# A change to a kernel

A Trainium2 kernel in raw Bass. Each change is traced through the code before it is run; then its result is given, and at the end why.

## The inputs

From the reference program:

~~~python
D_MODEL = 1024
BATCH = 1
SEQ = 256
DEPTH = 1
N_MEM = 256
EPS = 1e-6
GLA_HEADS = 4
GLA_DK = D_MODEL // (2 * GLA_HEADS)
GLA_DV = D_MODEL // GLA_HEADS
GLA_RANK = 16
GLA_GATE_NORM = 16.0
GLA_CHUNK = 64
DSA_HEADS = 8
DSA_KV_HEADS = 2
DSA_HD = D_MODEL // DSA_HEADS
IDX_HEADS = 8
IDX_DIM = 64
TOPK_MAX = 256
Q_BLOCK = 128
REL_BUCKETS = 32
REL_MAX_DIST = 128
X_HEADS = 4
X_HD = D_MODEL // X_HEADS
N_BRANCH = 3
SPLIT_SIZES = (
    GLA_HEADS * GLA_DK,
    GLA_HEADS * GLA_DK,
    GLA_HEADS * GLA_DV,
    GLA_RANK,
    GLA_HEADS * GLA_DV,
    DSA_HEADS * DSA_HD,
    DSA_KV_HEADS * DSA_HD,
    DSA_KV_HEADS * DSA_HD,
    IDX_HEADS * IDX_DIM,
    IDX_DIM,
    IDX_HEADS,
    DSA_HEADS * DSA_HD,
    X_HEADS * X_HD,
    X_HEADS * X_HD,
    N_BRANCH * D_MODEL,
)
W_IN_COLS = 11352
NORM_EPS = 1e-6
GDN_HEADS = 4
GDN_HEAD_DIM = 128
GDN_WIDTH = GDN_HEADS * GDN_HEAD_DIM
GDN_CONV = 4
GDN_CHUNK = 64
NSA_HEADS = 8
NSA_KV_GROUPS = 2
NSA_HEAD_DIM = 64
def setup_inputs(seed=0):
    out = dict(first_inputs(seed))
    for name, value in second_inputs(seed + 1).items():
        if name != "x":
            out[name + "_2"] = value
    return out
def setup_inputs(seed=0):
    import zlib
    import numpy as np
    out = dict(_drawn_inputs(seed))
    spreads = {}
    factors = {'g_mem': 8.0,
     'mix_norm_gain_2': 6.759,
     'gdn_out_norm_gain_2': 8.0,
     'cmp_pos_k_2': 64.0,
     'cmp_pos_v_2': 64.0,
     'ffn_norm_gain_2': 16.561,
     'b_gla_a': 4.151,
     'g_gla': 3.576}
    for name, (base, spread) in spreads.items():
        noise = np.random.default_rng([zlib.crc32(name.encode()), seed]).standard_normal(out[name].shape)
        drawn = base * np.exp(spread * noise) if base else spread * noise
        out[name] = jnp.asarray(drawn.astype(out[name].dtype))
    for name, factor in factors.items():
        out[name] = (out[name] * factor).astype(out[name].dtype)
    return out
~~~

## The kernel

This version passes the check below. Parts that the changes do not touch are left out, as marked.

~~~python
import math
from contextlib import ExitStack
import numpy as np
import concourse.bass as bass
from concourse import mybir
D = 1024
S = 256
KT = D // 128
TT = S // 128
H1, DK, DV, RANK = 4, 128, 256, 16
CH = 64
NCH = S // CH
# ... lines 13 to 21 left out
FT = FFN // 128
# ... lines 23 to 34 left out
    at = 0
# ... lines 36 to 45 left out
    def put(name, value, rows=128):
        at, width = CONST[name]
# ... lines 48 to 102 left out
def build(nc, A, consts, out):
# ... lines 104 to 108 left out
    mm = nc.tensor.matmul
# ... lines 110 to 114 left out
    with ctx:
# ... lines 116 to 141 left out
        prob_at, probT_at, tnh_at = region(3 * 512), region(3 * 512), region(2 * 512)
# ... lines 143 to 182 left out
        def flat(off, n, rows=128):
            assert off + n <= ARENA
            return arena[0:rows, off:off + n]
# ... lines 186 to 194 left out
        ident = const("ident")
# ... lines 196 to 209 left out
        sumsq, rstd, neg_max, p_sum, p_inv, var = (stat[:, 16 * i:16 * i + 16] for i in range(6))
        decay1 = stat[:, 96:112]
        prob, probT = tiled(prob_at, 3, 512), tiled(probT_at, 3, 512)
        nprobT = [flat(probT_at + 384 * i, 384) for i in range(4)]
# ... lines 214 to 218 left out
        state = (flat(xq_at, 1024), flat(xq_at + 1024, 1024), flat(mk_at + 1024, 1024))
        k_d = tiled(mk_at, 4, S)
        kt_tok, expo_last = tiled(mv_at, 8, 128), flat(mv_at + 1024, 1024)
        gq, gk = tiled(gq_at, 4, S), tiled(gk_at, 4, S)
        toep = tiled(gq_at, DH, 256)
        gv = tiled(gv_at, TT, D)
# ... lines 225 to 237 left out
        attT = tiled(relu_at, 8, 128)
# ... lines 239 to 241 left out
        raw, cv, ns = tiled(raw_at, 12, S + 3), tiled(cv_at, 12, S), tiled(ns_at, 8, S)
        v_tok, z2 = tiled(v_tok_at, TT, S), tiled(z2_at, 4, S)
# ... lines 244 to 247 left out
        pcT = flat(xres_at, 8 * S, 16)
# ... lines 249 to 261 left out
        kcT, vcn = flat(kcT_at, 16), flat(vcn_at, 128, 16)
# ... lines 263 to 269 left out
        def piece(w, c0, n, at=0, k0=0, k1=None):
# ... lines 271 to 321 left out
        for j in range(FT // 2):
            for half in range(2):
                k0 = 4 * half
                unit(f"gu{j}{'ab'[half]}", piece(gu, 256 * j, 256, 0, k0, k0 + 4),
                     piece(gu, FFN + 256 * j, 256, 256, k0, k0 + 4), width=512)
        for c in range(2):
            for q, k0 in enumerate(range(0, FT, 4)):
# ... lines 329 to 343 left out
        def full(name):
            n = turns[name]
            return bank_full[n % 8], n // 8 + 1
        def read(name):
            n = turns[name]
            return bank_read[n % 8], n // 8 + 1
        def bank_of(name):
            return banks[turns[name] % 8]
        merge_slots = [(kind, b, c) for c in range(2) for b in (0, 2) for kind in ("sg", "bo")]
        merge_slots += [(kind, 1, c) for c in range(2) for kind in ("sg", "bo")]
        def index_heads(t, j):
# ... lines 355 to 360 stand in the diff
            loads = [0] * NSLOT
            def open_bank(name):
                n = len(turns)
                turns[name] = n
                if n >= 8:
                    pe.wait_ge(bank_read[n % 8], n // 8)
                return banks[n % 8]
            def done(name, ins):
                ins.then_inc(full(name)[0], 1)
                splits_by[name] = len(splits)
# ... lines 371 to 536 left out
            for j in range(2):
                bank = open_bank(f"ax{j}")
                for hh in range(2):
                    h = 2 * j + hh
                    ins = mm(bank[:, 256 * hh:256 * hh + 256], w_up[:, 128 * h:128 * h + 128], gaT,
# ... lines 542 to 555 left out
            for j in range(TT):
                bank = open_bank(f"at{j}")
                for h in range(H1):
                    ins = mm(bank[:, 128 * h:128 * h + 128], k_d[:, h, 128 * j:128 * j + 128],
                             gq[:, h, 128 * j:128 * j + 128], start=True, stop=True)
                done(f"at{j}", ins)
            pe.wait_ge(signal("gla_kt"), 1)
            for j in range(TT):
                bank = open_bank(f"kt{j}")
                for h in range(H1):
                    ins = nc.tensor.transpose(bank[:, 128 * h:128 * h + 128], gk[:, h, 128 * j:128 * j + 128], ident)
# ... lines 567 to 598 stand in the diff
            for h in range(H1):
                pe.wait_ge(*read(f"og{h}"))
                bank = open_bank(f"yt{h}")
                for c in range(2):
                    for t in range(TT):
                        at = 256 * h + 128 * c
                        ins = nc.tensor.transpose(bank[:, 256 * c + 128 * t:256 * c + 128 * t + 128],
                                                  g_out[:, t, at:at + 128], ident)
                done(f"yt{h}", ins)
            def causal_logits(name, qT, kT_, r):
# ... lines 609 to 618 stand in the diff
                for hh in range(2):
                    h = 2 * j + hh
                    g = h // 4
                    pe.wait_ge(*read(f"dp{h}"))
                    o = bank[:, 256 * hh:256 * hh + 256]
                    mm(o, dv[:, 0, 128 * g:128 * g + 128], probT[:, h % 3, 0:256], start=True, stop=True)
                    ins = mm(o[:, 128:256], dv[:, 1, 128 * g:128 * g + 128], probT[:, h % 3, 256:384],
                             start=False, stop=True, skip_group_check=True)
# ... lines 627 to 630 left out
            def transpose_wide(tag, src, columns):
                for j in columns:
                    pe.wait_ge(signal(f"rows_{tag}"), j // 2 + 1)
                    bank = open_bank(f"T{tag}{j}")
                    for kk in range(2):
                        for t in range(TT):
                            k = 2 * j + kk
                            ins = nc.tensor.transpose(bank[:, 256 * kk + 128 * t:256 * kk + 128 * t + 128],
                                                      src[:, t, 128 * k:128 * k + 128], ident)
# ... lines 640 to 646 stand in the diff
                if s < DH:
                    causal_logits(f"dl{s}", dq[:, s, :], dk[:, s // 4, :], (0, 128))
                if kind == "bo":
                    branch_ready(b, 2 if b == 1 else 4)
# ... lines 651 to 670 left out
            for q in range(2):
                for i in range(KT):
                    s = slice(4 * q, 4 * q + 4)
# ... lines 674 to 677 left out
            for t in range(TT):
                s = slice(128 * t, 128 * t + 128)
# ... lines 680 to 744 left out
            for kv in range(2):
                pe.wait_ge(*read(f"sh{kv}"))
                for j in range(16):
                    ins = mm(bank[:, 32 * kv:32 * kv + 30], w[kv][:, j, :], cblk[kv][:, j, :], start=j == 0, stop=j == 15)
            done("hid", ins)
            unit_used["w1k"] = unit_used["w1v"] = full("hid")
            pe.wait_ge(*read("rb3"))
            for t in range(TT):
                bank = open_bank(f"kk{t}")
                for h in range(4):
                    ins = nc.tensor.transpose(bank[:, 128 * h:128 * h + 128], cv[:, 4 + h, 128 * t:128 * t + 128], ident)
                done(f"kk{t}", ins)
            for t in range(TT):
                bank = open_bank(f"vt{t}")
                for h in range(4):
                    ins = nc.tensor.transpose(bank[:, 128 * h:128 * h + 128], cv[:, 8 + h, 128 * t:128 * t + 128], ident)
                done(f"vt{t}", ins)
            for name, a in (("kg", 4), ("qg", 0)):
                for t in range(TT):
                    bank = open_bank(f"{name}{t}")
                    for h in range(4):
                        ins = mm(bank[:, 128 * h:128 * h + 128], cv[:, 4 + h, 128 * t:128 * t + 128],
# ... lines 767 to 771 left out
            for g in range(2):
                mm(bank[64 * g:64 * g + 64, 0:15], w2k, hid[:, 15 * g:15 * g + 15], start=True, stop=True)
            for g in range(2):
                ins = mm(bank[0:15, 64 + 64 * g:128 + 64 * g], hid[:, 32 + 15 * g:47 + 15 * g], w2v, start=True, stop=True)
# ... lines 776 to 788 stand in the diff
                for h in range(4):
                    ins = nc.tensor.transpose(bank[:, 128 * h:128 * h + 128], nAm[0][:, 4 * t + h, :], ident)
                done(f"t0{t}", ins)
            def level(n):
                pe.wait_ge(signal("level_mask"), n + 1)
                for t in range(TT):
                    pe.wait_ge(*read(f"{'t0' if n == 1 else 'xt' + str(n - 1)}{t}"))
                    bank = open_bank(f"lz{n}{t}")
                    for h in range(4):
                        ins = mm(bank[:, 128 * h:128 * h + 128], nAm[n % 2][:, 4 * t + h, :], TmT[:, 4 * t + h, :],
                                 start=True, stop=True)
                    done(f"lz{n}{t}", ins)
            def level_end(n):
                for t in range(TT):
                    pe.wait_ge(*read(f"lz{n}{t}"))
                    if n < 5:
                        bank = open_bank(f"xx{n}{t}")
                        for h in range(4):
                            ins = mm(bank[:, 128 * h:128 * h + 128], zst[:, 4 * t + h, :], Tm[:, 4 * t + h, :],
                                     start=True, stop=True)
                        done(f"xx{n}{t}", ins)
                    bank = open_bank(f"xt{n}{t}")
                    for h in range(4):
# ... lines 812 to 837 stand in the diff
            wide_tokens("ma0", h_parts)
            level_end(1)
            pe.wait_ge(signal("cprob"), 1)
            for j in range(4):
                bank = open_bank(f"cp{j}")
                for hh in range(2):
                    for t in range(TT):
                        ins = nc.tensor.transpose(bank[0:15, 256 * hh + 128 * t:256 * hh + 128 * t + 128],
                                                  pc[:, t, 16 * (2 * j + hh):16 * (2 * j + hh) + 15], ident)
# ... lines 847 to 857 left out
            nsa_logits(0)
            nsa_logits(1)
            level_end(5)
            for t in range(TT):
                pe.wait_ge(*read(f"xt5{t}"))
                bank = open_bank(f"u{t}")
                for h in range(4):
                    ins = mm(bank[:, 128 * h:128 * h + 128], TmT[:, 4 * t + h, :], vb[:, 4 * t + h, :], start=True, stop=True)
                done(f"u{t}", ins)
                bank = open_bank(f"wt{t}")
                for h in range(4):
                    ins = mm(bank[:, 128 * h:128 * h + 128], kbe[:, 4 * t + h, :], TmT[:, 4 * t + h, :], start=True, stop=True)
                done(f"wt{t}", ins)
            def gdn_chunk(c):
                t, r = c // 2, 64 * (c % 2)
                if c > 0:
# ... lines 874 to 876 left out
                    for h in range(4):
                        ins = mm(bank[r:r + 64, 128 * h:128 * h + 128], wT[:, 4 * t + h, r:r + 64],
                                 gstate[c - 1][:, 128 * h:128 * h + 128], start=True, stop=True)
                    done(f"ws{c}", ins)
            def gdn_state(c):
                t, r = c // 2, 64 * (c % 2)
                pe.wait_ge(*((signal("v_new"), 1) if c == 0 else read(f"ws{c}")))
                bank = open_bank(f"gs{c}")
                for h in range(4):
                    ins = mm(bank[:, 128 * h:128 * h + 128], kdt[r:r + 64, 4 * t + h, :], v_new[r:r + 64, 4 * t + h, :],
# ... lines 887 to 894 stand in the diff
            nsa_step(0)
            gdn_state(0)
            nsa_step(1)
# ... lines 898 to 910 left out
            for t in range(TT):
                bank = open_bank(f"gd{t}")
                for h in range(4):
                    o = bank[:, 128 * h:128 * h + 128]
                    mm(o, qkT[:, 4 * t + h, :], v_new[:, 4 * t + h, :], start=True, stop=True)
                    for c in (2 * t, 2 * t + 1):
                        if c > 0:
                            r = 64 * (c % 2)
                            ins = mm(o[r:r + 64, :], egc[:, h, 64 * c:64 * c + 64],
                                     gstate[c - 1][:, 128 * h:128 * h + 128], start=False, stop=True,
                                     skip_group_check=True)
# ... lines 922 to 925 left out
            for j in range(2):
                bank = open_bank(f"gt{j}")
                for hh in range(2):
# ... lines 929 to 962 left out
            for c in range(2):
                for t in range(TT):
                    open_bank(f"wd{c}{t}")
                for q, k0 in enumerate(range(0, FT, 4)):
                    k1 = min(k0 + 4, FT)
                    if c == 0:
                        if q == 1:
                            ffn_transposes(FT // 2 - 1)
                        pe.wait_ge(*read(f"fT{k1 // 2 - 1}"))
# ... lines 972 to 980 left out
        def _(sp):
            for t in range(TT):
                sp.dma_start(xres[:, t, :], A["x"][0, 128 * t:128 * t + 128, :]).then_inc(signal(f"x_in{t}"), 16)
            sp.dma_start(ident, consts[:, 0:128]).then_inc(signal("ident_in"), 16)
            for i, name in enumerate(order):
# ... lines 986 to 1019 left out
                if name == "zd3":
                    sp.wait_ge(*full("og3"))
                    sp.wait_ge(*full("kt1"))
# ... lines 1023 to 1026 left out
                if name == "sg11b":
                    sp.wait_ge(*full("do3"))
# ... lines 1029 to 1037 left out
                if name == "w2o0a":
                    sp.wait_ge(*full("no3"))
# ... lines 1040 to 1063 left out
        def _(sc):
# ... lines 1065 to 1071 left out
            def squares(tag, src, col, t, wait):
                sc.wait_ge(*wait)
                act(probT[:, 0:2, :].rearrange("p a b -> p (a b)"), src[:, t, :], ACT.Square,
                    accum_out=sumsq[:, col + t:col + t + 1]).then_inc(signal(f"sumsq_{tag}"), 1)
# ... lines 1076 to 1088 left out
            def bank_ready(name):
                highs(splits_by[name] + 2)
                sc.wait_ge(*full(name))
            def bank_reader(name):
                return bank_read[turns[name] % 8]
            def copy(name, dst, src=None, scale=None, inc=None):
                bank_ready(name)
                src = bank_of(name)[:, :] if src is None else src
                act(dst, src, ACT.Copy, scale=1.0 if scale is None else scale).then_inc(inc or bank_reader(name), 1)
            def high_of_transposed(tag, hi):
                for j in range(4):
                    sc.wait_ge(*full(f"T{tag}{j}"))
                    for kk in range(2):
                        k = 2 * j + kk
                        ins = act(hi[:, k, :], bank_of(f"T{tag}{j}")[:, 256 * kk:256 * kk + 256], ACT.Copy,
                                  scale=gain[tag][:, k:k + 1])
# ... lines 1105 to 1112 left out
            def tanh(user, src, bank=None, wait=None, inc=None, n=512):
# ... lines 1114 to 1121 left out
                act(tnh[:, i % 2, 0:n], src, ACT.Tanh, scale=0.5).then_inc(inc or signal("tanh_done"), 1)
# ... lines 1123 to 1155 left out
            def cross_exp(h):
                highs(splits_by[f"xl{h}"] + 2)
                sc.wait_ge(signal("xmax"), h + 1)
                if h == 3:
                    sc.wait_ge(*full("xp0"))
                for t in range(TT):
                    ins = act(prob[:, h % 3, 256 * t:256 * t + 256], bank_of(f"xl{h}")[:, 256 * t:256 * t + 256],
                              ACT.Exp, bias=neg_max[:, 2 * h + t:2 * h + t + 1], scale=256 ** -0.5,
                              accum_out=p_sum[:, 2 * h + t:2 * h + t + 1])
                ins.then_inc(bank_reader(f"xl{h}"), 1)
            def cross_copy(h):
                if h == 3:
                    sc.wait_ge(*full("xo0"))
# ... lines 1169 to 1180 left out
            sc.wait_ge(*full("xl3"))
# ... lines 1182 to 1189 left out
            act(expo, expo, ACT.Ln, bias=1.0).then_inc(signal("gate_ln"), 1)
# ... lines 1191 to 1194 left out
            act(cumlog, expo, ACT.Exp, scale=1 / 16).then_inc(signal("gate_exp"), 1)
            act(k_d, expo, ACT.Exp, scale=-1 / 16).then_inc(signal("gate_exp"), 1)
            act(decay1.rearrange("p (h c) -> p h c", h=4),
                expo.rearrange("p h (c t) -> p h c t", t=CH)[:, :, :, CH - 1], ACT.Exp, scale=1 / 16)
            copy_wide("gv1", gv, 1)
            highs(splits_by["gv11"] + 2)
            sc.wait_ge(signal("gate_diff"), 1)
            act(expo_last, expo_last, ACT.Exp, scale=1 / 16).then_inc(signal("gate_exp"), 1)
# ... lines 1203 to 1206 left out
            for j in range(TT):
                copy(f"kt{j}", kt_tok[:, 4 * j:4 * j + 4, :].rearrange("p a b -> p (a b)"))
            for j in range(4):
                bank_tanh(f"zg{j}")
            for h in range(H1):
                bank_ready(f"og{h}")
                for t in range(TT):
                    ins = act(probT[:, 2, 0:256], bank_of(f"og{h}")[:, 256 * t:256 * t + 256], ACT.Square,
                              accum_out=sumsq[:, 8 + 2 * h + t:9 + 2 * h + t])
# ... lines 1216 to 1228 left out
                sc.wait_ge(*read(f"yt{j}"))
                branch_high(0, j, zg)
            def causal_exp(pre, i):
# ... lines 1232 to 1239 stand in the diff
                    bank_ready(f"T{tag}{j}")
                    act(pair(hi, j), bank_of(f"T{tag}{j}")[:, :], ACT.Copy, scale=0.5).then_inc(signal(f"high_{tag}"), 1)
            for s, (kind, b, c) in enumerate(merge_slots):
                if s < DH:
                    causal_exp("d", s)
# ... lines 1245 to 1251 left out
                if 1 <= s <= DH:
                    i = s - 1
                    if i >= 3:
                        sc.wait_ge(*full(f"do{(i - 3) // 2}"))
                    sc.wait_ge(*full(f"dp{i}"))
                    act(probT[:, i % 3, 0:384], bank_of(f"dp{i}")[:, 0:384], ACT.Copy).then_inc(bank_reader(f"dp{i}"), 1)
# ... lines 1258 to 1276 left out
            act(row_beta, bank_of("ba")[0:4, 0:256], ACT.Tanh, scale=0.5).then_inc(signal("beta_tanh"), 1)
# ... lines 1278 to 1280 left out
            act(row_b, row_b, ACT.Ln, bias=1.0).then_inc(signal("alpha_ln"), 1)
# ... lines 1282 to 1286 left out
            act(row_b, row_gc, ACT.Exp).then_inc(signal("row_exp"), 1)
            act(row_last, row_last, ACT.Exp).then_inc(signal("row_exp"), 1)
# ... lines 1289 to 1301 left out
            for j in range(4):
                act(pair(sq, j), pair(cv, j), ACT.Square, scale=0.5).then_inc(signal("squares"), 1)
            for j in range(2):
                bank_tanh(f"z{j}")
            for j in range(2):
                bank_ready(f"gb{j}")
                act(pair(egc, j), bank_of(f"gb{j}")[:, :], ACT.Exp).then_inc(signal("egc"), 1)
# ... lines 1309 to 1311 left out
            act(pc[:, :, 0:30], hb, ACT.Tanh, scale=0.5).then_inc(signal("hid_tanh"), 1)
            sc.wait_ge(signal("d_min"), 1)
            act(qkT, qkT, ACT.Exp).then_inc(signal("d_exp"), 1)
            act(nA, nA, ACT.Exp, scale=-1.0).then_inc(signal("d_exp"), 1)
            bank_ready("kcv")
            act(kcT[:, 0:15], bank_of("kcv")[:, 0:15], ACT.Copy, scale=0.5)
            act(vcn[0:15, :], bank_of("kcv")[0:15, 64:192], ACT.Copy, scale=0.5).then_inc(bank_read[turns["kcv"] % 8], 1)
            sc.wait_ge(signal("cmax"), 1)
            pcv = pc.rearrange("p t (h n) -> p (t h) n", n=16)[:, :, 0:15]
            act(pcv, pcv, ACT.Exp).then_inc(signal("cexp"), 1)
# ... lines 1322 to 1324 left out
            def merge_gate(name):
                dst, c = (ma, mb)[name[1] == "b"], int(name[2])
                for t in range(TT):
                    title = f"{name}{t}"
                    bank_ready(title)
                    act(dst[:, t, 512 * c:512 * c + 512], bank_of(title)[:, :], ACT.Tanh, scale=0.5)\
                        .then_inc(bank_reader(title), 1)
            def nsa_copy(i):
                if i >= 4:
                    sc.wait_ge(*full(f"no{(i - 4) // 4}"))
                copy(f"np{i}", nprobT[i % 4], bank_of(f"np{i}")[:, 0:384])
            level_copy(1)
            merge_gate("ma0")
            for j in range(4):
                copy(f"cp{j}", pcT[0:15, 512 * j:512 * j + 512], bank_of(f"cp{j}")[0:15, :])
            level_copy(2)
            merge_gate("ma1")
            level_copy(3)
            merge_gate("mb0")
# ... lines 1344 to 1359 stand in the diff
                if i == 6:
                    for t in range(TT):
                        bank_ready(f"gd{t}")
                        for h in range(4):
                            ins = act(tnh[:, 0, 0:128], bank_of(f"gd{t}")[:, 128 * h:128 * h + 128], ACT.Square,
                                      accum_out=sumsq[:, 8 + 4 * t + h:9 + 4 * t + h])
# ... lines 1366 to 1371 stand in the diff
            high_of_rows("2", m2_hi, range(4))
            highs(splits_by["w2o11"] + 2)
            for t in range(TT):
# ... lines 1375 to 1389 left out
        def _(gp):
            step = stepper(gp, "pool_step")
            step(gp.memset(mhalf, -0.5))
            def rsqrt_mean(tag, col, n, width, count=1):
                gp.wait_ge(signal(f"sumsq_{tag}"), count)
                step(nc.gpsimd.tensor_scalar(var[:, col:col + n], sumsq[:, col:col + n], 1 / width, EPS, ALU.mult, ALU.add))
# ... lines 1396 to 1402 left out
            gp.memset(attT, 0.0).then_inc(signal("att_zero"), 1)
            for h in range(H1):
# ... lines 1405 to 1424 left out
            for i, (name, a, n) in enumerate((("r0", 0, 2), ("r1", 2, 1), ("r2", 4, 2), ("r3", 6, 2))):
                gp.wait_ge(*full(name))
                cosb = const("cos").unsqueeze(1).broadcast_to([128, n, S])
                nc.gpsimd.tensor_tensor(ns[:, a:a + n, :], ns[:, a:a + n, :], cosb, ALU.mult).then_inc(signal("rope_cos"), 1)
# ... lines 1429 to 1434 left out
            def level_mask(n):
                if n >= 2:
                    gp.wait_ge(*full(f"lz{n - 2}1" if n > 2 else "t01"))
# ... lines 1438 to 1454 left out
        def _(ve):
# ... lines 1456 to 1472 left out
            def bank_ready(name):
                lows(splits_by[name] + 2)
                ve.wait_ge(*full(name))
# ... lines 1476 to 1499 left out
            def twice_silu(name, dst):
# ... lines 1501 to 1504 left out
                stt(dst, tnh[:, i % 2, :], 1.0, bank_of(name)[:, :], ALU.add, ALU.mult).then_inc(reader(name), 1)
            ve.wait_ge(*full("par0"))
# ... lines 1507 to 1573 left out
            tt_(pen, pen, diag3, ALU.add).then_inc(signal("pen_ready"), 1)
# ... lines 1575 to 1622 left out
            for c in range(NCH - 1):
                for j in range(2):
                    bank_ready(f"kv{c}{j}")
                    for hh in range(2):
                        h = 2 * j + hh
                        s = slice(256 * h, 256 * h + 256)
                        src = bank_of(f"kv{c}{j}")[:, 256 * hh:256 * hh + 256]
                        if c == 0:
                            ins = nc.vector.tensor_copy(state[0][:, s], src)
                        else:
                            ins = stt(state[c][:, s], state[c - 1][:, s], decay1[:, 4 * h + c:4 * h + c + 1], src,
                                      ALU.mult, ALU.add)
                    ins.then_inc(reader(f"kv{c}{j}"), 1)
                    ve.wait_ge(*read(f"kv{c}{j}"))
            twice_silu("zg2", pair(zg, 2))
            twice_silu("zg3", pair(zg, 3))
            for h in range(H1):
                bank_ready(f"og{h}")
                ve.wait_ge(signal("rstd_g"), h + 1)
                for t in range(TT):
                    ins = tsc(g_out[:, t, 256 * h:256 * h + 256], bank_of(f"og{h}")[:, 256 * t:256 * t + 256],
                              rstd[:, 8 + 2 * h + t:9 + 2 * h + t], None, ALU.mult)
                ins.then_inc(reader(f"og{h}"), 1)
            for j in range(4):
                twice_silu(f"zd{j}", pair(zd, j))
            for h in range(H1):
                bank_ready(f"yt{h}")
                for c in range(2):
                    ins = stt(zg[:, 2 * h + c, :], bank_of(f"yt{h}")[:, 256 * c:256 * c + 256], g_gla_half[:, c:c + 1],
                              zg[:, 2 * h + c, :], ALU.mult, ALU.mult)
                ins.then_inc(reader(f"yt{h}"), 1)
# ... lines 1654 to 1664 stand in the diff
                ve.wait_ge(*full(f"do{j}"))
                stt(pair(zd, j), bank_of(f"do{j}")[:, :], 0.5, pair(zd, j), ALU.mult, ALU.mult).then_inc(reader(f"do{j}"), 1)
            def causal_norm(pre, i, gate=None):
                ve.wait_ge(signal(pre + "exp"), i + 1)
                c = 2 * (i % 8)
                step(nc.vector.reciprocal(p_inv[:, c:c + 2], p_sum[:, c:c + 2]))
# ... lines 1671 to 1677 stand in the diff
            for b, src in ((2, zx), (0, zg)):
                for j in range(4):
                    low_of_pair(b, j, src)
            def merge(b, c):
                for t in range(TT):
# ... lines 1683 to 1685 left out
                    ve.wait_ge(*full(name))
                    ve.wait_ge(*read(f"sg{b}{c}{t}"))
                    ins = stt(dst, tnh[:, tanh_users.index(name) % 2, :], 1.0, bank_of(name)[:, :], ALU.add, ALU.mult)
                    ins.then_inc(reader(name), 1)
                    if b > 0:
                        ve.wait_ge(*read(name))
                        ins = tt_(whole, whole, dst, ALU.add)
# ... lines 1693 to 1696 left out
            for s, (kind, b, c) in enumerate(merge_slots):
# ... lines 1698 to 1720 left out
            for t in range(TT):
                r = rstd_of("wo", 4, t)
                step(stt(xn[:, t, :], xn[:, t, :], r, g_post, ALU.mult, ALU.mult))
                tt_(xres[:, t, :], xres[:, t, :], xn[:, t, :], ALU.add).then_inc(signal("x_mid"), 1)
# ... lines 1725 to 1729 left out
            tsc(row_a, bank_of("ba")[0:4, 256:512], dt_bias, None, ALU.add).then_inc(reader("ba"), 1)
# ... lines 1731 to 1744 left out
            def silu_of(j):
# ... lines 1746 to 1748 left out
                stt(pair(cv, j), tnh[:, i % 2, :], 1.0, pair(cv, j), ALU.add, ALU.mult).then_inc(signal("silu_done"), 1)
# ... lines 1750 to 1768 left out
            for i, (name, a, n) in enumerate((("r0", 0, 2), ("r1", 2, 1), ("r2", 4, 2), ("r3", 6, 2))):
# ... lines 1770 to 1776 left out
                tt_(ns[:, a:a + n, :], ns[:, a:a + n, :], tmp, ALU.add).then_inc(signal("rope_done"), 1)
            for j in range(2):
                twice_silu(f"z{j}", pair(z2, j))
            for kv in range(2):
# ... lines 1781 to 1789 left out
                ins.then_inc(reader(f"sh{kv}"), 1)
            bank_ready("ss")
            tsc(norm_cols, bank_of("ss")[:, 0:16], EPS, None, ALU.add).then_inc(reader("ss"), 1)
# ... lines 1793 to 1826 left out
            ve.wait_ge(*full("vt1"))
# ... lines 1828 to 1842 left out
            for g in range(2):
                bank_ready(f"cs{g}")
                for t in range(TT):
# ... lines 1846 to 1848 left out
                    ins = stt(ph, bh, 64 ** -0.5, cn, ALU.mult, ALU.add)
                ins.then_inc(reader(f"cs{g}"), 1)
# ... lines 1851 to 1854 left out
            step(nc.vector.reduce_max(neg_max, pcv, X))
            tt_(pcv, pcv, per_head(neg_max), ALU.subtract).then_inc(signal("cmax"), 1)
            ib = ident.unsqueeze(1).broadcast_to([128, 8, 128])
            ve.wait_ge(signal("level_mask"), 1)
            tt_(Tm, nAm[0], ib, ALU.add).then_inc(signal("T_start"), 1)
            for t in range(TT):
                bank_ready(f"t0{t}")
                tt_(TmT[:, 4 * t:4 * t + 4, :], by_head(f"t0{t}"), ident.unsqueeze(1).broadcast_to([128, 4, 128]), ALU.add)\
                    .then_inc(reader(f"t0{t}"), 1)
            ve.wait_ge(signal("cexp"), 1)
            step(nc.vector.reduce_sum(p_sum, pcv, X))
            step(nc.vector.reciprocal(p_inv, p_sum))
# ... lines 1867 to 1874 left out
            def level_add(n):
                for t in range(TT):
                    s = slice(4 * t, 4 * t + 4)
                    bank_ready(f"xt{n}{t}")
                    if n < 5:
                        tt_(Tm[:, s, :], Tm[:, s, :], by_head(f"xx{n}{t}"), ALU.add).then_inc(reader(f"xx{n}{t}"), 1)
                    tt_(TmT[:, s, :], TmT[:, s, :], by_head(f"xt{n}{t}"), ALU.add).then_inc(reader(f"xt{n}{t}"), 1)
# ... lines 1882 to 1893 stand in the diff
                t, r = c // 2, slice(64 * (c % 2), 64 * (c % 2) + 64)
                s = slice(4 * t, 4 * t + 4)
                if c == 0:
# ... lines 1897 to 1903 left out
            def chunk_state(c):
                bank_ready(f"gs{c}")
                for h in range(4):
                    s = slice(128 * h, 128 * h + 128)
# ... lines 1908 to 1910 left out
                    else:
                        ins = stt(gstate[c][:, s], gstate[c - 1][:, s], decay1[:, 4 * h + c:4 * h + c + 1], src,
                                  ALU.mult, ALU.add)
                ins.then_inc(reader(f"gs{c}"), 1)
            def low_of_out(r):
                ve.wait_ge(signal("oT_high"), r + 1)
                tt_(oT_lo[:, r, :], bank_of(f"no{r}")[:, 0:256], oT_hi[:, r, :].bitcast(F), ALU.subtract)\
                    .then_inc(reader(f"no{r}"), 1)
# ... lines 1919 to 1926 stand in the diff
                    low_of_out(i // 4 - 1)
                if i in (0, 2, 4):
                    chunk_state(i // 2)
                if i in (1, 3, 5):
                    chunk_new((i + 1) // 2)
                if i == 6:
                    ve.wait_ge(signal("rstd_d"), 1)
                    for t in range(TT):
# ... lines 1935 to 1940 stand in the diff
                stt(pair(z2, j), bank_of(f"gt{j}")[:, :], g_gdn_half, pair(z2, j), ALU.mult, ALU.mult)\
                    .then_inc(reader(f"gt{j}"), 1)
            for j in range(2):
                ve.wait_ge(signal("z2_high"), j + 1)
                tt_(pair(z2_lo, j), pair(z2, j), pair(z2_hi, j).bitcast(F), ALU.subtract).then_inc(signal("z2_split"), 1)
            for c in range(2):
                for name, g in (("bg", ma), ("bn", mb)):
                    for t in range(TT):
# ... lines 1949 to 1951 left out
                        stt(v, v, 1.0, bank_of(title)[:, :], ALU.add, ALU.mult).then_inc(reader(title), 1)
                ve.wait_ge(*read(f"bn{c}1"))
                tt_(ma[:, :, 512 * c:512 * c + 512], ma[:, :, 512 * c:512 * c + 512], mb[:, :, 512 * c:512 * c + 512], ALU.add)\
# ... lines 1955 to 1958 left out
            for c in range(2):
                for t in range(TT):
# ... lines 1961 to 1963 left out
                    tt_(v, v, bank_of(title)[:, :], ALU.add).then_inc(reader(title), 1)
# ... lines 1965 to 1986 left out
            for c in range(2):
                for t in range(TT):
                    bank_ready(f"wd{c}{t}")
                    v = xres[:, t, 512 * c:512 * c + 512]
                    tt_(v, v, bank_of(f"wd{c}{t}")[:, :], ALU.add).then_inc(reader(f"wd{c}{t}"), 1)
# ... lines 1992 to 2011 left out
~~~

## The check

Each version is built for the chip and then run in the instruction-level simulator with its race detector on. The run must end, and the outputs must be finite and agree with the reference within bounds. A version can fail by a data race, a semaphore race, a deadlock, NaN or inf, wrong values, a read of memory that it has not written, or a refusal by the build. The simulator fills memory that was never written with NaN and refuses most reads of bytes that still belong to an earlier tile. The race detector takes semaphore waits and drains, with what follows from them, as order. Queue order serves between TensorE's matmuls and transposes, except in the row-tile case below; on another engine it does not order a compute instruction's write after an earlier compute instruction's read, whatever the distance. It also counts as data races, when nothing orders them, two engines on one PSUM bank and 32-partition quadrant, reads included; two matmuls from different row tiles of one tiling mode into one bank and quadrant; and two Pool instructions in which different Q7 cores both read or both write the same 16 partitions, the cores being counted from each operand's start partition. A wait on an engine's compute instruction covers its earlier compute instructions. Most reads of SBUF or PSUM bytes last written under another tensor's name are refused, padding included.

## Change 1, to the kernel above

~~~diff
--- before.py
+++ after.py
@@ -355,6 +355,11 @@
             if t == 0:
                 return [2 * hh + j for hh in range(4)]
             return [4 * (j // 2) + j % 2 + 2 * hh for hh in range(2)]
+        def sparse_prob(h):
+            return prob[:, h % 3, 0:384]
+        def nsa_prob(i):
+            return flat(prob_at + 384 * (i % 4), 384)
+        causal_rows = {"d": (sparse_prob, 3), "n": (nsa_prob, 4)}
         block = ctx.enter_context(nc.Block())
         @block.tensor
         def _(pe):
@@ -567,32 +572,33 @@
                 done(f"kt{j}", ins)
             project_channels("zg0", h_parts)
             project_channels("zg1", h_parts)
-            for c in range(NCH - 1):
-                r = 64 * (c % 2)
-                pe.wait_ge(*read(f"kt{c // 2}"))
+            for t, chunks in enumerate(((0, 1), (2,))):
+                pe.wait_ge(*read(f"kt{t}"))
                 for j in range(2):
-                    bank = open_bank(f"kv{c}{j}")
+                    for c in chunks:
+                        open_bank(f"kv{c}{j}")
                     for hh in range(2):
                         h = 2 * j + hh
-                        ins = mm(bank[:, 256 * hh:256 * hh + 256], kt_tok[r:r + 64, 4 * (c // 2) + h, :],
-                                 gv[r:r + 64, c // 2, 256 * h:256 * h + 256], start=True, stop=True)
-                    done(f"kv{c}{j}", ins)
+                        for c in chunks:
+                            r = 64 * (c % 2)
+                            ins = mm(bank_of(f"kv{c}{j}")[:, 256 * hh:256 * hh + 256], kt_tok[r:r + 64, 4 * t + h, :],
+                                     gv[r:r + 64, t, 256 * h:256 * h + 256], start=True, stop=True)
+                            if hh == 1:
+                                done(f"kv{c}{j}", ins)
             project_channels("zg2", h_parts)
             project_channels("zg3", h_parts)
+            pe.wait_ge(*read("at1"))
             for h in range(H1):
-                if h == 0:
-                    pe.wait_ge(*read("at1"))
-                    pe.wait_ge(*read("kv21"))
                 bank = open_bank(f"og{h}")
                 for t in range(TT):
-                    o = bank[:, 256 * t:256 * t + 256]
-                    mm(o, attT[:, 4 * t + h, :], gv[:, t, 256 * h:256 * h + 256], start=True, stop=True)
-                    for c in (2 * t, 2 * t + 1):
-                        if c > 0:
-                            r = 64 * (c % 2)
-                            ins = mm(o[r:r + 64, :], gq[:, h, 64 * c:64 * c + 64],
-                                     state[c - 1][:, 256 * h:256 * h + 256], start=False, stop=True,
-                                     skip_group_check=True)
+                    mm(bank[:, 256 * t:256 * t + 256], attT[:, 4 * t + h, :], gv[:, t, 256 * h:256 * h + 256],
+                       start=t == 0, stop=False, skip_group_check=True)
+            pe.wait_ge(*read("kv21"))
+            for h in range(H1):
+                for c in range(1, NCH):
+                    r, a = 64 * (c % 2), 256 * (c // 2)
+                    ins = mm(bank_of(f"og{h}")[r:r + 64, a:a + 256], gq[:, h, 64 * c:64 * c + 64],
+                             state[c - 1][:, 256 * h:256 * h + 256], start=False, stop=True, skip_group_check=True)
                 done(f"og{h}", ins)
             for j in range(4):
                 project_channels(f"zd{j}", h_parts)
@@ -609,10 +615,10 @@
                 bank = open_bank(name)
                 mm(bank[:, 0:128], qT[r[0]:r[1], 0:128], kT_[r[0]:r[1], 0:128], start=True, stop=True)
                 done(name, mm(bank[:, 128:384], qT[r[0]:r[1], 128:256], kT_[r[0]:r[1], :], start=True, stop=True))
-            def causal_transposes(name, i):
+            def causal_transposes(name, rows):
                 bank = open_bank(name)
-                for a, b in ((0, 0), (128, 128), (256, 256)):
-                    ins = nc.tensor.transpose(bank[:, b:b + 128], prob[:, i, a:a + 128], ident)
+                for a in (0, 128, 256):
+                    ins = nc.tensor.transpose(bank[:, a:a + 128], rows[:, a:a + 128], ident)
                 done(name, ins)
             def sparse_out(j):
                 bank = open_bank(f"do{j}")
@@ -640,7 +646,7 @@
                     done(f"T{tag}{j}", ins)
             def sparse_transposes(h):
                 pe.wait_ge(signal("dprob"), h + 1)
-                causal_transposes(f"dp{h}", h % 3)
+                causal_transposes(f"dp{h}", sparse_prob(h))
             def branch_ready(b, n):
                 pe.wait_ge(signal(f"y{b}_split"), n)
             for s, (kind, b, c) in enumerate(merge_slots):
@@ -776,13 +782,15 @@
             done("kcv", ins)
             pe.wait_ge(*read("kcv"))
             for g in range(2):
-                bank = open_bank(f"cs{g}")
-                for t in range(TT):
-                    for r in range(4):
-                        at = 64 * t + 16 * r
-                        ins = mm(bank[:, at:at + 15], ns[64 * g:64 * g + 64, 4 + r, 128 * t:128 * t + 128],
+                open_bank(f"cs{g}")
+            for t in range(TT):
+                for r in range(4):
+                    at = 64 * t + 16 * r
+                    for g in range(2):
+                        ins = mm(bank_of(f"cs{g}")[:, at:at + 15], ns[64 * g:64 * g + 64, 4 + r, 128 * t:128 * t + 128],
                                  kcT[64 * g:64 * g + 64, 0:15], start=True, stop=True)
-                done(f"cs{g}", ins)
+                        if t == TT - 1 and r == 3:
+                            done(f"cs{g}", ins)
             pe.wait_ge(signal("level_mask"), 1)
             for t in range(TT):
                 bank = open_bank(f"t0{t}")
@@ -812,26 +820,35 @@
                         ins = mm(bank[:, 128 * h:128 * h + 128], Tm[:, 4 * t + h, :], zst[:, 4 * t + h, :],
                                  start=True, stop=True)
                     done(f"xt{n}{t}", ins)
-            def nsa_logits(i):
-                h, b = i // 2, i % 2
-                r, g = h // 2, h % 2
-                causal_logits(f"nl{i}", ns[:, 4 + r, :], ns[:, 1 + b, :], (64 * g, 64 * g + 64))
+            def nsa_logits(p):
+                r, b = p // 2, p % 2
+                for g in range(2):
+                    open_bank(f"nl{2 * p + g}")
+                for a, e, q0, k1 in ((0, 128, 0, 128), (128, 384, 128, 256)):
+                    for g in range(2):
+                        i, half = 2 * p + g, slice(64 * g, 64 * g + 64)
+                        ins = mm(bank_of(f"nl{i}")[:, a:e], ns[half, 4 + r, q0:q0 + 128], ns[half, 1 + b, 0:k1],
+                                 start=True, stop=True)
+                        if e == 384:
+                            done(f"nl{i}", ins)
             def nsa_transposes(i):
                 pe.wait_ge(signal("nprob"), i + 1)
-                causal_transposes(f"np{i}", i % 3)
+                causal_transposes(f"np{i}", nsa_prob(i))
             def nsa_out(r):
                 bank = open_bank(f"no{r}")
+                outs = [bank[64 * g:64 * g + 64, 0:256] for g in range(2)]
+                for b in range(2):
+                    for q in range(2):
+                        for g in range(2):
+                            i = 4 * r + 2 * b + g
+                            v0 = 128 * b + 64 * g
+                            if q == 0:
+                                pe.wait_ge(*read(f"np{i}"))
+                            mm(outs[g][:, 128 * q:256], v_tok[:, q, v0:v0 + 64],
+                               nprobT[i % 4][:, 256 * q:256 + 128 * q], start=b == 0 and q == 0, stop=False,
+                               skip_group_check=True)
                 for g in range(2):
-                    o = bank[64 * g:64 * g + 64, 0:256]
-                    for b in range(2):
-                        i = 2 * (2 * r + g) + b
-                        v0 = 128 * b + 64 * g
-                        pT = nprobT[i % 4]
-                        pe.wait_ge(*read(f"np{i}"))
-                        mm(o, v_tok[:, 0, v0:v0 + 64], pT[:, 0:256], start=b == 0, stop=False, skip_group_check=True)
-                        mm(o[:, 128:256], v_tok[:, 1, v0:v0 + 64], pT[:, 256:384], start=False, stop=False,
-                           skip_group_check=True)
-                    ins = mm(o, vcn[0:15, 64 * g:64 * g + 64], pcT[0:15, 256 * (4 * g + r):256 * (4 * g + r) + 256],
+                    ins = mm(outs[g], vcn[0:15, 64 * g:64 * g + 64], pcT[0:15, 256 * (4 * g + r):256 * (4 * g + r) + 256],
                              start=False, stop=True, skip_group_check=True)
                 done(f"no{r}", ins)
             level(1)
@@ -887,8 +904,8 @@
                              start=True, stop=True)
                 done(f"gs{c}", ins)
             def nsa_step(i):
-                if i + 2 < 16:
-                    nsa_logits(i + 2)
+                if i % 2 == 0 and i // 2 + 2 < 8:
+                    nsa_logits(i // 2 + 2)
                 nsa_transposes(i)
                 if i % 4 == 3:
                     nsa_out(i // 4)
@@ -1232,8 +1249,8 @@
                 sc.wait_ge(*read(f"{pre}l{i}"))
                 for t, (a, b) in enumerate(((0, 128), (128, 384))):
                     c = 2 * (i % 8) + t
-                    ins = act(prob[:, i % 3, a:b], prob[:, i % 3, a:b], ACT.Exp, bias=neg_max[:, c:c + 1], scale=-1.0,
-                              accum_out=p_sum[:, c:c + 1])
+                    v = causal_rows[pre][0](i)[:, a:b]
+                    ins = act(v, v, ACT.Exp, bias=neg_max[:, c:c + 1], scale=-1.0, accum_out=p_sum[:, c:c + 1])
                 ins.then_inc(signal(pre + "exp"), 1)
             def high_of_rows(tag, hi, columns):
                 for j in columns:
@@ -1344,16 +1361,14 @@
             level_copy(4)
             merge_gate("mb1")
             level_copy(5)
-            causal_exp("n", 0)
-            causal_exp("n", 1)
+            for i in range(4):
+                causal_exp("n", i)
             for t in range(TT):
                 if t == 0:
                     sc.wait_ge(*full("xt51"))
                 copy(f"u{t}", u_tok[:, 4 * t:4 * t + 4, :].rearrange("p a b -> p (a b)"))
                 copy(f"wt{t}", wT[:, 4 * t:4 * t + 4, :].rearrange("p a b -> p (a b)"))
             for i in range(16):
-                if i + 2 < 16:
-                    causal_exp("n", i + 2)
                 nsa_copy(i)
                 if i % 4 == 3:
                     copy(f"no{i // 4}", oT_hi[:, i // 4, :], bank_of(f"no{i // 4}")[:, 0:256], inc=signal("oT_high"))
@@ -1366,6 +1381,8 @@
                             if 4 * t + h < 7:
                                 step(ins)
                     ins.then_inc(signal("sumsq_d"), 1)
+                if i + 4 < 16:
+                    causal_exp("n", i + 4)
             for j in range(2):
                 sc.wait_ge(*read(f"gt{j}"))
                 act(pair(z2_hi, j), pair(z2, j), ACT.Copy).then_inc(signal("z2_high"), 1)
@@ -1654,11 +1671,12 @@
             def causal_scores(pre, i, scale, add):
                 name = f"{pre}l{i}"
                 bank_ready(name)
-                if i >= 3:
-                    ve.wait_ge(*full(f"{pre}p{i - 3}"))
+                rows, slots = causal_rows[pre]
+                if i >= slots:
+                    ve.wait_ge(*full(f"{pre}p{i - slots}"))
                 c = 2 * (i % 8)
                 for t, (a, b) in enumerate(((0, 128), (128, 384))):
-                    ins = nc.vector.tensor_tensor_reduce(prob[:, i % 3, a:b], bank_of(name)[:, a:b], add[:, a:b], -scale, 3e38,
+                    ins = nc.vector.tensor_tensor_reduce(rows(i)[:, a:b], bank_of(name)[:, a:b], add[:, a:b], -scale, 3e38,
                                                          ALU.add, ALU.min, accum_out=neg_max[:, c + t:c + t + 1])
                 ins.then_inc(reader(name), 1)
             def sparse_gate(j):
@@ -1671,7 +1689,7 @@
                 if gate is not None:
                     step(tt_(p_inv[:, c:c + 2], p_inv[:, c:c + 2], gate, ALU.mult))
                 for t, (a, b) in enumerate(((0, 128), (128, 384))):
-                    v = prob[:, i % 3, a:b]
+                    v = causal_rows[pre][0](i)[:, a:b]
                     ins = tsc(v, v, p_inv[:, c + t:c + t + 1], None, ALU.mult)
                 ins.then_inc(signal(pre + "prob"), 1)
             lows(splits_by["zd3"] + 2)
@@ -1882,12 +1900,12 @@
             def nsa_scores(i):
                 causal_scores("n", i, 64 ** -0.5, diag3)
             def nsa_norm(i):
-                r, g, b = i // 4, (i // 2) % 2, i % 2
+                r, b, g = i // 4, (i // 2) % 2, i % 2
                 causal_norm("n", i, gate_tok[:, :, 3 * (4 * g + r) + 1 + b])
             for n in range(1, 5):
                 level_add(n)
-            nsa_scores(0)
-            nsa_scores(1)
+            for i in range(4):
+                nsa_scores(i)
             level_add(5)
             nsa_norm(0)
             def chunk_new(c):
@@ -1919,8 +1937,6 @@
             ve.wait_ge(signal("q_decayed"), 1)
             chunk_new(0)
             for i in range(16):
-                if i + 2 < 16:
-                    nsa_scores(i + 2)
                 if i + 1 < 16:
                     nsa_norm(i + 1)
                 if i >= 4 and i % 4 == 0:
@@ -1935,6 +1951,8 @@
                         s = slice(4 * t, 4 * t + 4)
                         rb = rstd[:, 8 + 4 * t:12 + 4 * t].unsqueeze(2).broadcast_to([128, 4, 128])
                         tt_(nA[:, s, :], by_head(f"gd{t}"), rb, ALU.mult).then_inc(reader(f"gd{t}"), 1)
+                if i + 4 < 16:
+                    nsa_scores(i + 4)
             low_of_out(3)
             for j in range(2):
                 bank_ready(f"gt{j}")
~~~

### Trace

1. Hunks in order.
   - Helpers: `sparse_prob` (old 512-wide slots), `nsa_prob` (four 384-wide slots at `prob_at`), `causal_rows`.
   - `kv`: chunks 0 and 1 interleaved per `j`; open order kv00, kv10, kv01, kv11, kv20, kv21.
   - `og`: all attention matmuls first, then the state matmuls after `read("kv21")`; flags changed.
   - `causal_transposes` takes rows instead of a slot index; `sparse_transposes` follows.
   - `cs`: two banks open, g interleaved.
   - `nsa_logits(p)` opens two banks; `nsa_out` is reordered; the index becomes i = 4r+2b+g.
   - `nsa_step` issues logits on even i.
   - Scalar: four `causal_exp` up front, then i+4 at the end of each trip.
   - Vector: `causal_scores`, `causal_norm` and `nsa_norm` indices; four scores up front, then i+4 at the end of the trip.

2. Slots. `flat(prob_at + 384 * (i % 4), 384)` gives 0, 384, 768, 1152, ending at 1536, and the region is `region(3 * 512)` = 1536. It fits exactly. Both views are cut from `arena`, so the tensor name is the same. `sparse_prob` is the old expression.

3. Is a slot overwritten too early? Scores(4) waits `full("np0")`; scores(15) waits `full("np11")`. PE raised np0 after reading slot 0, and it had waited `nprob` >= 1, which follows norm(0). `causal_exp` waits `read(nl i)`, raised by the scores that filled the slot. Norm waits `nexp`. Each of the three in-place passes is ordered. For the first four, earlier sparse readers are covered: `sparse_gate` waits `full(do j)`, which on PE follows the dp transposes. Other uses of the once-spare columns are in omitted lines; cross attention used full 512 rows, and its PE readers precede the sparse ones.

4. Statistics columns c = 2*(i%8) repeat after eight. Scores(8) runs in vector trip 4, after norm(0) waited `nexp` >= 1, so exp(0) has read `neg_max`. Exp(8) waits `read("nl8")`, which follows norm(0) on Vector, so `p_sum` is free. `p_inv` for norm(8): `nexp` >= 9 follows nsa_copy(4) on ScalarE, which waits np4, which waits `nprob` >= 5, later than norm(0)'s reads. Four ahead is within eight.
   The compressed stage used `neg_max` too; scores(0..3) come after `ve.wait_ge(signal("cexp"), 1)`, itself behind `cmax`. Closed.

5. `kv`, t=0, j=0: kv00 from rows 0:64, kv10 from rows 64:128, alternating. The Trainium skill's PSUM page says different row tiles may not write one bank at once; here the two row tiles have different banks, and each bank's two hh matmuls share a row tile. With at0 as turn N: at1 N+1, kt0, kt1, zg0, zg1 at N+2 to N+5, kv00 N+6, kv10 N+7, kv01 N+8 (needs at0 read), kv11 (at1), kv20 (kt0), kv21 (kt1). None of those reads depends on a kv bank. Vector reads kv00, kv01, kv10, kv11, and all four complete without Vector reading any kv first. Chunk 2 waits `read("kt1")`. No cycle.

6. `og` order. Turns: zg2 and zg3 take the banks of zg0 and zg1; og0 to og3 need kv00, kv10, kv01, kv11 read. Vector's kv loop needs no og result, so this advances. `attT` is guarded by `read("at1")`, still ahead; `gv` was already read by the kv matmuls. The states are read only after `read("kv21")`, the last state write. Each og bank is separate, so holding four open is legal.

7. `og` flags. t=0: start=True on 128 partitions clears bits of the whole bank, then writes columns 0:256. t=1: start=False finds clear bits at 256:512 and overwrites. Then c=1 goes to rows 64:128, a=0; c=2 to rows 0:64, a=256; c=3 to rows 64:128, a=256; all bits set, so all add. Nothing restarts the bank in between. These matmuls contract over 128 rows, so there is one row tile. Rows 0:64 of columns 0:256 end on stop=False. Does that matter? The PSUM page says the last flag has no observable effect, and `skip_group_check=True` is on every one. The old per-t start has gone, so no half loses its sum. `done` follows c=3. Values hold.

8. `cs`. Rows 64*g go to bank cs{g}: different row tiles, different banks. At t=1, r=3 both `done` calls fire, g=0 then g=1. Repeated start=True clears bits, not data, and nothing accumulates. cs1's open needs a turn eight back, not cs0. Closed.

9. `nsa_logits(p)`: p=0 gives r=0, b=0, banks nl0 (g=0) and nl1 (g=1); p=7 gives r=3, b=1, nl14 and nl15. Columns 0:128 use q 0:128, k 0:128; columns 128:384 use q 128:256, k 0:256, as before. Row tiles go to separate banks. `nsa_norm` decodes r=i//4, b=(i//2)%2, g=i%2, the inverse of 4r+2b+g, and picks gate column 3*(4g+r)+1+b. `nsa_out` uses the same i. Consistent.

10. `nsa_out`: q=0 takes nprobT columns 0:256 into 0:256; q=1 takes 256:384 into 128:256. Start comes only at b=0, q=0 for each g. Does g=1's start clear g=0's bits? The zero region is the bank times the quadrants written; g=0 owns partitions 0:64, g=1 owns 64:128. It does not. K is 128 throughout, then 15 from row 0. The waits on np{4r} to np{4r+3} come before each first use. nsa_copy(4..7) waits `full("no0")`, so slots are not overwritten early.

11. Deadlock, numbering from nl0 = 1: nl0–3 are 1–4, xt50 5, xt51 6, u0 7, wt0 8, u1 9 (nl0 read), wt1 10 (nl1 read). Vector does scores 0–3 before level_add(5), and nl0–3 precede `level_end(5)` on PE, so no cycle.
    nsa_step(0): nl4 11, nl5 12, np0 13 (xt50 read). gs0 14, np1 15. Lines 898 to 910 are left out; with the gdn calls alternating as Vector consumes them: ws1 16, nl6 17, nl7 18, np2 19, which needs nl4 read. Vector trip 0 does norm(1), chunk_state(0), then scores(4), which needs np0 and nl4, both issued. gs1 20 needs nl5: trip 1 has norm(2), chunk_new(1) (ws1 issued), scores(5). np3 21, no0 22.

12. Middle trip: no0 needs copies 0–3. ScalarE reaches copy 3 after exp(6), which needs scores(6) in trip 2, behind gs1 (issued at 20). Then ScalarE copies no0 before exp(7), so low_of_out(0) in trip 4 can go. ws2 23; nl8 24; nl9 25 (nl6 read); np4 26 needs nl7, scores(7) in trip 3 behind ws2 (issued). nl10 at 30 needs no0 read, met in trip 4 by low_of_out(0). Norm(7) in trip 6 needs exp(7), in ScalarE trip 3. gd then runs, and scores(10) and exp(10) follow it on both engines.

13. Last trips: nl14 and nl15 issue at step 10. Norm(12) in trip 11 needs exp(12), ScalarE trip 8, after scores(12) in trip 8. Scores(15) in trip 11 needs np11, whose `nprob` >= 12 comes from norm(11) in trip 10. no2 needs copy 11, after exp(14), after scores(14) in trip 10, which needs np10 (norm(10), trip 9). Trip 12's low_of_out(2) follows. No wait closes a loop.

14. Weighing. No fault was found. The riskiest access is the reuse of the packed slots by scores(i+4), closed by `ve.wait_ge(*full(f"{pre}p{i - slots}"))`; next is the og accumulation, closed by `start=t == 0`. What remains is the omitted interleaving in lines 898 to 910 and other users of the spare `prob` columns. The forecast is that the check passes.

Verdict before the run: it passes the check (chance of passing: 84 in 100).

### Result

The version passed the check. It also gave the right result on a Trainium2 chip.

## Why change 1 passed

A near version deadlocked:

~~~text
DeadlockException: Deadlock detected!
simulate(): machine quiescent with 49 timeline(s) still parked — deadlock:
  core 0 I-4538: parked on SemWait { wait: SyncWait { sync_type: semaphore, id: 115, ant_name: Some("bank_read7"), wait_mode: sem_ge_imm, wait_value: Some(33), wait_reg: None }, receive_overhead_ns: 29 }
  core 0 I-6076: parked on SemWait { wait: SyncWait { sync_type: semaphore, id: 106, ant_name: Some("bank_full6"), wait_mode: sem_ge_imm, wait_value: Some(35), wait_reg: None }, receive_overhead_ns: 0 }
[cut]
~~~

From that version to this one:

~~~diff
--- before.py
+++ after.py
@@ -593,5 +593,5 @@
                 for t in range(TT):
                     mm(bank[:, 256 * t:256 * t + 256], attT[:, 4 * t + h, :], gv[:, t, 256 * h:256 * h + 256],
-                       start=True, stop=True)
+                       start=t == 0, stop=False, skip_group_check=True)
             pe.wait_ge(*read("kv21"))
             for h in range(H1):
@@ -1371,6 +1371,4 @@
             for i in range(16):
                 nsa_copy(i)
-                if i + 4 < 16:
-                    causal_exp("n", i + 4)
                 if i % 4 == 3:
                     copy(f"no{i // 4}", oT_hi[:, i // 4, :], bank_of(f"no{i // 4}")[:, 0:256], inc=signal("oT_high"))
@@ -1384,4 +1382,6 @@
                                 step(ins)
                     ins.then_inc(signal("sumsq_d"), 1)
+                if i + 4 < 16:
+                    causal_exp("n", i + 4)
             for j in range(2):
                 sc.wait_ge(*read(f"gt{j}"))
~~~

The riskiest place was ScalarE's order in trip 6. There `causal_exp("n", 10)` waits `read("nl10")`, which Vector raises in `nsa_scores(10)`. Vector issues that at the end of its own trip 6, after `ve.wait_ge(signal("rstd_d"), 1)`. By its name, `rstd_d` comes from Pool's `rsqrt_mean`, which waits `signal(f"sumsq_{tag}")`; that call is not printed. ScalarE raises `sumsq_d` in its `if i == 6:` block. The passing version puts `causal_exp("n", i + 4)` after that block, so the squares are issued before ScalarE waits for Vector.

The near version put the exponential right after `nsa_copy(i)`. ScalarE then waits for scores(10), Vector for `rstd_d`, and the squares stand behind ScalarE's wait: a cycle on every schedule. The rule comes from the code: each engine blocks at a wait before its later instructions.

The message reports a quiescent machine with 49 parked timelines and does not name the pair. `bank_full6` at 35 waits for turn 278, work that PE never reaches; SP's `sp.wait_ge(*full("no3"))` fits it. `bank_read7` at 33 fits the reader of turn 263, or an open of turn 271 in the same bank. If only the NSA steps open banks from np7 on, no3 comes 15 turns after np7, so turn 263 is np7: PE's wait in `nsa_out(1)` for the copy that ScalarE reaches only after `causal_exp("n", 10)`. The passing version also ran correctly on the chip; no chip run of the near version is shown.

The trace in hindsight. Step 12 decided it: "gd then runs, and scores(10) and exp(10) follow it on both engines" names the order that the near version broke, though it does not spell out the loop through `sumsq_d` and `rstd_d`. Recounted, 384 * 4 = 1536, the printed turns 1 to 15 of step 11 modulo eight, and the trips of norm, scores and exp agree with the code. Steps 11 and 12 rested on left-out lines 898 to 910 for the place of the ws and gs calls. The pass settles in the simulator that this interleaving has no deadlock and that other users of the spare `prob` columns do not race, the two doubts left open in step 14.

To carry over. When a software-pipelined loop moves a wait on another engine within a trip, check every one-off block in that trip: a signal which the other engine needs before answering must be issued ahead of the wait.
